# A change to a kernel

A Trainium2 kernel in Tile for eight cores. Each change is traced through the code before it is run; then its result is given, and at the end why.

## The inputs

From the reference program:

~~~python
D_MODEL = 1024
BATCH = 1
SEQ = 1024
DEPTH = 2
GRID_W = 64
CTX_LEN = 256
HEAD_DIM = 64
NA_HEADS = 6
NA_DIM = NA_HEADS * HEAD_DIM
NA_ROWS = 8
NA_COLS = 16
NA_QBLOCK = 16
NA_KSPAN = 32
HG_HEADS = 6
HG_DK = 64
HG_DV = 64
HG_DIM = HG_HEADS * HG_DV
HG_CHUNK = 64
CONV_DIM = 256
CONV_WIDTH = 3
MIX_DIM = NA_DIM + HG_DIM + CONV_DIM
N_EXPERTS = 16
EXPERT_DIM = 512
EC_CAPACITY_FACTOR = 2
ROPE_BASE = 10000.0
NORM_EPS = 1e-6
N_MOD = 6
kernel_name = 'hybrid_na_hgrn2_shortconv_ecmoe_dit'
_drawn_inputs = setup_float32
def setup_float32(seed: int = 0) -> dict:
    key = jax.random.key(0)
    ks = jax.random.split(key, 20)
    nrm = jax.random.normal
    d = D_MODEL
    in_cols = sum(_in_sizes())
    return {
        'x': nrm(ks[0], (BATCH, SEQ, d), jnp.float32),
        'c': nrm(ks[1], (BATCH, d), jnp.float32),
        'ctx': nrm(ks[2], (BATCH, CTX_LEN, d), jnp.float32),
        'c_ctx': nrm(ks[3], (d,), jnp.float32),
        'w_mod': nrm(ks[4], (DEPTH, d, N_MOD * d), jnp.float32) * (0.5 * d ** -0.5),
        'b_mod': 0.02 * nrm(ks[5], (DEPTH, N_MOD * d), jnp.float32),
        'norm1_w': 1.0 + 0.1 * nrm(ks[6], (DEPTH, d), jnp.float32),
        'w_in': nrm(ks[7], (DEPTH, d, in_cols), jnp.float32) * d ** -0.5,
        'na_q_norm': 1.0 + 0.1 * nrm(ks[8], (DEPTH, HEAD_DIM), jnp.float32),
        'na_k_norm': 1.0 + 0.1 * nrm(ks[9], (DEPTH, HEAD_DIM), jnp.float32),
        'na_rpb': 0.5 * nrm(ks[10], (DEPTH, NA_HEADS, 2 * NA_ROWS - 1, 2 * NA_COLS - 1), jnp.float32),
        'hg_lb_logits': nrm(ks[11], (2, DEPTH, HG_HEADS * HG_DK), jnp.float32),
        'hg_norm': 1.0 + 0.1 * nrm(ks[12], (DEPTH, HG_DV), jnp.float32),
        'conv_w': nrm(ks[13], (DEPTH, CONV_WIDTH, CONV_DIM), jnp.float32) * CONV_WIDTH ** -0.5,
        'w_out': nrm(ks[14], (DEPTH, MIX_DIM, d), jnp.float32) * MIX_DIM ** -0.5,
        'norm2_w': 1.0 + 0.1 * nrm(ks[15], (DEPTH, d), jnp.float32),
        'w_router': nrm(ks[16], (DEPTH, d, N_EXPERTS), jnp.float32) * d ** -0.5,
        'w_exp_gate': nrm(ks[17], (DEPTH, N_EXPERTS, d, EXPERT_DIM), jnp.float32) * d ** -0.5,
        'w_exp_up': nrm(ks[18], (DEPTH, N_EXPERTS, d, EXPERT_DIM), jnp.float32) * d ** -0.5,
        'w_exp_down': nrm(ks[19], (DEPTH, N_EXPERTS, EXPERT_DIM, d), jnp.float32) * EXPERT_DIM ** -0.5,
    }
def setup_float32(seed=0):
    import zlib
    import numpy as np
    out = dict(_drawn_inputs(seed))
    spreads = {}
    factors = {'ctx': 2.939, 'na_q_norm': 8.0, 'na_k_norm': 8.0, 'na_rpb': 6.267, 'hg_norm': 3.305}
    for name, (base, spread) in spreads.items():
        noise = np.random.default_rng([zlib.crc32(name.encode()), seed]).standard_normal(out[name].shape)
        drawn = base * np.exp(spread * noise) if base else spread * noise
        out[name] = jnp.asarray(drawn.astype(out[name].dtype))
    for name, factor in factors.items():
        out[name] = (out[name] * factor).astype(out[name].dtype)
    return out
def setup_inputs():
    return {k: jnp.asarray(v).astype(jnp.bfloat16) for k, v in setup_float32(0).items()}
~~~

## The kernel

This version passes the check below. Parts that the changes do not touch are left out, as marked.

~~~python
import numpy as np
import ml_dtypes
import concourse.bass as bass
from concourse import mybir
BF = mybir.dt.bfloat16
F32 = mybir.dt.float32
AF = mybir.ActivationFunctionType
ALU = mybir.AluOpType
AX = mybir.AxisListType
G8 = [list(range(8))]
T, C, TC = 128, 32, 160
RB = 4
NEG = -1e30
FMIN = float(np.exp(-9.0))
def _tap(nc, name, ap):
    pass
# ... lines 17 to 27 left out
def _tables():
    t = {}
    eye = np.eye(128, dtype=np.float32)
    rot = np.zeros((128, 128), np.float32)
# ... lines 32 to 35 left out
        rot[src, m] = -1.0 if blk % 2 == 0 else 1.0
    bones = np.kron(np.eye(2), np.ones((64, 64))).astype(np.float32) / 64.0
    mk = np.zeros((128, 2, 128), np.float32)
    s = np.arange(128)
    same = (s[:, None] // 32) == (s[None, :] // 32)
    mk[:, 0] = same & (s[:, None] <= s[None, :])
    mk[:, 1] = same & (s[:, None] >= s[None, :])
# ... lines 43 to 49 stand in the diff
    cnt = np.tile(128.0 * (7 - np.arange(8, dtype=np.float32)), (128, 1))
    t["cf"] = np.concatenate([eye, rot, cnt], axis=1)
    t["cbf"] = np.concatenate([t["cbf"], rst.astype(ml_dtypes.bfloat16)], axis=1)
    inv = 10000.0 ** (-np.arange(16, dtype=np.float32) / 16.0)
    pc = np.zeros((8, 128, 320 + 192), np.float32)
    nam = np.full((8, 128, 10, 64), NEG, np.float32)
    for c in range(8):
# ... lines 57 to 72 left out
        kb = min(max(c - 2, 0), 3)
        for q in range(128):
            r, col = 2 * c + q // 64, q % 64
            rs = min(max(r - 4, 0), 8)
# ... lines 77 to 83 stand in the diff
def kernel(tc, ins, outs):
    nc = tc.nc
    V, S, Gp, PE = nc.vector, nc.scalar, nc.gpsimd, nc.tensor
    tabs = {k: nc.inline_tensor(v, name="tab_" + k) for k, v in _tables().items()}
    pid = nc.partition_id()
    kb = (0xFE40 >> (pid * 2)) % 4
    def exch(items):
        with tc.collective(replica_groups=G8, shared_outs=[it[0] for it in items], sems=len(items)) as cc:
            incs = []
            for sem, (o, i, kind, pat) in zip(cc.sems, items):
                incs.append(cc.remote_dma_broadcast_einops(o, i, remote_sem=sem, **{kind: pat}))
            for sem, inc, it in zip(cc.sems, incs, items):
                cc.wait_inc(sem, inc, acquire=[it[0]])
    from contextlib import ExitStack
    es = ExitStack()
    with es:
        cp = es.enter_context(tc.sbuf_pool(name="cp", bufs=1))
        wp = es.enter_context(tc.sbuf_pool(name="wp", bufs=1))
        xp = es.enter_context(tc.sbuf_pool(name="xp", bufs=1))
        ps = es.enter_context(tc.psum_pool(name="ps", bufs=1))
        def b1(shape=(128, 512), dt=F32):
            return ps.tile(list(shape), dt, name="b1", tag="b1", bufs=4)
        def b2(shape=(128, 1024), dt=F32):
            return ps.tile(list(shape), dt, name="b2", tag="b2", bufs=2)
# ... lines 108 to 114 left out
        nam = cp.tile([128, 640], BF, name="nam")
# ... lines 116 to 119 left out
        eps = cp.tile([128, 1], F32, name="eps")
        bones1 = cp.tile([128, 1], BF, name="bones1")
        lb = cp.tile([128, 6], F32, name="lb")
        omlb = cp.tile([128, 6], F32, name="omlb")
        khat = cp.tile([128, 6, 4, 160], BF, name="khat")
        qbd = cp.tile([128, 6, 5, 4, 2, 8], BF, name="qbd")
# ... lines 126 to 131 stand in the diff
        identf, rot, rst = cf[:, 0:128], cf[:, 128:256], cbf[:, 2176:3136]
        cosT, sinT = pcs[:, 0:160], pcs[:, 160:320]
        segm = pcs[:, 320:512].rearrange("p (g d s) -> p g d s", g=2, d=6)
        rel1 = (0x02444468 >> (pid * 4)) % 16
        rp = nc.dram_tensor("rp", [2, 6, 26, 128], BF)
# ... lines 137 to 143 left out
        def load_mc(l, eng):
            mc = cp.tile([128, 2, 6, 8], F32, name="mc", tag="mc", bufs=2)
# ... lines 146 to 148 left out
        def ring(src, gate=None):
            w = wp.tile([128, 8, 384], BF, name="win", tag="win", bufs=RB)
            n = src.shape[2]
            if gate is not None:
                Gp.tensor_copy(w[0:1, 0, 0:1], gate)
            nc.sync.dma_start(out=w[:, :, 0:n], in_=src)
            return w
# ... lines 156 to 162 stand in the diff
            for i, ci in list(enumerate(WORD))[i0:i1]:
                out[ci] = ring(v_[:, :, ci * 384:(ci + 1) * 384], gate if i < RB else None)
            return out
        def load_wo(l):
            v_ = ins["w_out"][l].rearrange("(b p) n -> p b n", p=128)
# ... lines 168 to 186 left out
        with tc.manual_schedule(engines={ET.SP, ET.Activation, ET.DVE, ET.Pool, ET.PE}):
# ... lines 188 to 220 left out
            nc.scalar.dma_start(out=pcs[:], in_=tabs["pc"][bass.ds(pid, 1)].rearrange("a p f -> (a p) f"))
            nc.scalar.dma_start(out=rp[:].rearrange("l h r q -> (l h) (r q)"), in_=zt[:])
        load_win(0, None, RB, 10, wins[0])
        nc.scalar.dma_start(out=nam[:], in_=tabs["nam"][bass.ds(pid, 1)].rearrange("a p f -> (a p) f"))
        with nc.allow_non_contiguous_dma("small"):
# ... lines 226 to 231 stand in the diff
        V.tensor_tensor(lb[:], lb[:], omlb[:], ALU.add)
# ... lines 233 to 247 stand in the diff
                nc.scalar.dma_start(out=gr[:], in_=modd[l][0:1, lo:lo + 1024].to_broadcast([128, 1024]))
                if last:
                    return gr, None
# ... lines 251 to 272 stand in the diff
            with tc.sbuf_pool(name="ap%d" % l, bufs=1, reuse_waits="tile") as ap:
# ... lines 274 to 287 stand in the diff
                        ss = ap.tile([128, 1], F32, name="ss", tag="ss", bufs=2)
                        S.activation(xn[0:np_], xt[:], AF.Square, accum_out=ss[0:np_])
                        rstd_(ss[0:np_], ss[0:np_], 1.0 / 1024)
                        V.tensor_scalar(xn[0:np_], xt[:], ss[0:np_], None, ALU.mult)
                    for kk in range(2):
                        pt = b1()
# ... lines 294 to 296 left out
                        for k4 in range(4):
                            k = kk * 4 + k4
                            src = pt[:, k4 * np_:(k4 + 1) * np_]
                            dst = outs_[:, k, col0:col0 + np_]
# ... lines 301 to 309 left out
                def pfeat(ci, out):
                    w = wins[l][ci]
                    for b in range(3):
                        for k in range(8):
                            PE.matmul(out[:, b * 160:(b + 1) * 160], lhsT=w[:, k, b * 128:(b + 1) * 128], rhs=hT[:, k, :], start=(k == 0), stop=(k == 7), skip_group_check=True)
                def ptok(ci):
                    w = wins[l][ci]
                    pl, pc_ = b1(), b1()
                    for k in range(8):
                        PE.matmul(pl[:, 0:384], lhsT=hT[:, k, 0:128], rhs=w[:, k, :], start=(k == 0), stop=(k == 7))
# ... lines 320 to 368 stand in the diff
                zz = pz[:].rearrange("p (d f) -> p d f", d=2)[:, :, 0:480]
                gl = ap.tile([128, 960], F32, name="gl", tag="f960", bufs=4)
                sg = ap.tile([128, 960], F32, name="sg", tag="f960", bufs=4)
                S.activation(sg[:].rearrange("p (d f) -> p d f", d=2), zz, AF.Tanh, scale=0.5)
                kk_ = ap.tile([128, 960], BF, name="kk", tag="kk")
                if l == 0:
                    V.tensor_scalar(sg[:], sg[:], 0.5, 0.5, ALU.mult, ALU.add)
                else:
                    for d_ in range(6):
                        V.tensor_scalar(sg[:, d_ * 160:(d_ + 1) * 160], sg[:, d_ * 160:(d_ + 1) * 160], omlb[:, d_:d_ + 1], lb[:, d_:d_ + 1], ALU.mult, ALU.add)
                V.tensor_scalar(gl[:], sg[:], FMIN, None, ALU.max)
                S.activation(gl[:], gl[:], AF.Ln)
                Gp.tensor_scalar(kk_[:], sg[:], -1.0, 1.0, ALU.mult, ALU.add)
# ... lines 382 to 389 stand in the diff
                S.activation(i_l[:], pl[:, 0:384], AF.Copy)
                S.activation(i_c[:], pc_[0:32, 0:384], AF.Copy)
                for c in range(4):
                    Gp.tensor_copy(vbd[32 * c:32 * c + 32, :, c], i_l[32 * c:32 * c + 32, :].rearrange("p (h v) -> p h v", h=6))
                ph = b1()
                pfeat(3, ph)
                hq = ap.tile([128, 480], BF, name="hq")
# ... lines 397 to 441 stand in the diff
                Gp.tensor_tensor(v32(xi, 1), tot[1].to_broadcast([128, 15, 32]), v32(ee, 1), ALU.subtract)
                qin = ap.tile([128, 960], BF, name="qin")
                kbr = ap.tile([128, 960], BF, name="kbr", tag="h960", bufs=2)
                S.activation(qin[:, 0:480], pp[:, 0:480], AF.Exp)
                S.activation(qin[:, 480:960], xi[:, 480:960], AF.Exp)
# ... lines 447 to 463 left out
                S.activation(pcl[:], pcl[:], AF.Exp)
                qc = ap.tile([128, 6, 4, 32], BF, name="qc")
                Gp.tensor_tensor(qc[:], qin[:].rearrange("p (d c s) -> p d c s", d=6, c=5)[:, :, 0:4], pcl[:].unsqueeze(3).to_broadcast([128, 6, 4, 32]), ALU.mult)
                ptl = b1((128, 6, 128), BF)
                ptc = b1((32, 6, 128), BF)
# ... lines 469 to 476 stand in the diff
                for d2 in range(3):
                    pkv = b1()
                    for dd in range(2):
                        d_ = 2 * d2 + dd
                        for hh in range(2):
# ... lines 482 to 500 left out
                kvall = [ap.tile([128, 8, 6, 64], BF, name="kva%d" % g_, tag="k6", bufs=2) for g_ in range(2)]
# ... lines 502 to 515 left out
                bg = ap.tile([128, 2, 160], BF, name="bg")
                S.activation(u_s[:].rearrange("p b t -> p (b t)"), pb_[:, 160:480], AF.Copy)
                S.activation(bg[:].rearrange("p b t -> p (b t)"), pa[:, 0:320], AF.Copy)
                for b, src in ((0, pa[:, 320:480]), (1, pb_[:, 0:160])):
                    V.tensor_tensor(zp[:, b, 1:129], src[:, 0:128], u_s[:, b, 0:128], ALU.mult)
                    V.tensor_tensor(zp[:, b, 131:163], src[:, 128:160], u_s[:, b, 128:160], ALU.mult)
                zs = ap.tile([128, 2, 4], BF, name="zs")
                for i, col in enumerate((1, 128, 131, 162)):
# ... lines 524 to 551 stand in the diff
                    for dd in range(2):
                        d_ = 2 * d2 + dd
# ... lines 554 to 558 left out
                if not last:
                    pscc = b1()
                    for d_ in range(6):
                        o4 = pscc[0:32, d_ * 64:d_ * 64 + 64].rearrange("p (h b t) -> p h b t", h=2, b=4)
                        for b in range(4):
                            PE.matmul(o4[:, :, b], lhsT=khat[:, d_, b, 128:160], rhs=qbd[:, d_, 4, b], start=True, stop=True, skip_group_check=True)
# ... lines 565 to 570 stand in the diff
                        q3 = slice(3 * d_, 3 * d_ + 3)
                        for g_, pos in ((0, pl_), (1, pc2)):
# ... lines 573 to 589 left out
                    for d_ in range(2):
                        q3 = slice(3 * d_, 3 * d_ + 3)
                        plan = ((0, 8 if d_ == 0 else 0), (1, 0 if d_ == 0 else 8)) if tg == 0 else ((1, 0 if d_ == 0 else 8),)
                        for gi, (g_, pos) in enumerate(plan):
                            wk = ap.tile([128, 8, 3, 64], BF, name="wk", tag="f960", bufs=4)
                            eng = V if gi == 0 else Gp
# ... lines 596 to 598 left out
                    sc = ap.tile([128, 6, 64], BF, name="sc%d" % tg, tag="v_l" if tg == 0 else "sc1")
                    S.activation(sc[:].rearrange("p d v -> p (d v)"), pst[:, 0:384], AF.Copy)
                    return sc
                sc_l = core_state(0)
# ... lines 603 to 609 stand in the diff
                    pr, hh = h // 2, h % 2
                    rr = slice(64 * hh, 64 * hh + 64)
                    oc = slice(pr * 64, pr * 64 + 64)
# ... lines 613 to 637 left out
                for np_, p, mx, gs in outs_o:
# ... lines 639 to 641 left out
                    for hh in range(2):
                        S.activation(yv[:, hh], p[hh][0:np_, 0:192].rearrange("p (h v) -> p h v", h=3), AF.Square)
                    ms = ap.tile([128, 6], F32, name="ms", tag="ms", bufs=2)
                    V.tensor_reduce(ms[0:np_], y2, AX.X, ALU.add)
                    rstd_(ms[0:np_], ms[0:np_], 1.0 / 64)
# ... lines 647 to 680 stand in the diff
                _tap(nc, "mixk%d" % l, mixk[:])
                if not last:
                    pco = b1()
                    for hs in ((0, 1, 2, 3), (4, 5)):
                        n_ = len(hs) * 32
                        sp = b1()
                        for i, h in enumerate(hs):
                            pr, hh = h // 2, h % 2
                            rr = slice(64 * hh, 64 * hh + 64)
                            PE.matmul(sp[32 * i:32 * i + 32, 0:256], lhsT=qkT[rr, pr, 128:160], rhs=kct[rr, pr], start=True, stop=True, skip_group_check=True, tile_position=(64 * hh, 32 * i))
                        nm = ap.tile([128, 1], F32, name="nmc", tag="nm", bufs=3)
                        V.tensor_reduce(nm[0:n_], sp[0:n_, 0:256], AX.X, ALU.max)
                        V.tensor_scalar(nm[0:n_], nm[0:n_], -0.125, None, ALU.mult)
                        pb = ap.tile([128, 256], BF, name="pbc", tag="pbc", bufs=2)
# ... lines 695 to 726 left out
            with tc.sbuf_pool(name="ep%d" % l, bufs=1, reuse_waits="tile") as ap:
# ... lines 728 to 804 left out
                    at = ap.tile([16, 128], F32, name="at", tag="at", bufs=2)
# ... lines 806 to 954 left out
~~~

## The check

Each version is built for the chip and then run in the instruction-level simulator with its race detector on. The run must end, and the outputs must be finite and agree with the reference within bounds. A version can fail by a data race, a semaphore race, a deadlock, NaN or inf, wrong values, a read of memory that it has not written, or a refusal by the build. The simulator fills memory that was never written with NaN and refuses most reads of bytes that still belong to an earlier tile. Tile gives a tile its slot at its first write; tiles of one tag take their slots in the order in which the code first writes them, while other ready work may be reordered; a deadlock over slots is found when the kernel is built. The race detector takes semaphore waits and drains, with what follows from them, as order. Queue order serves between TensorE's matmuls and transposes, except in the row-tile case below; on another engine it does not order a compute instruction's write after an earlier compute instruction's read, whatever the distance. It also counts as data races, when nothing orders them, two engines on one PSUM bank and 32-partition quadrant, reads included; two matmuls from different row tiles of one tiling mode into one bank and quadrant; and two Pool instructions in which different Q7 cores both read or both write the same 16 partitions, the cores being counted from each operand's start partition. A wait on an engine's compute instruction covers its earlier compute instructions. Most reads of SBUF or PSUM bytes last written under another tensor's name are refused, padding included.

## Change 1, to the kernel above

~~~diff
--- before.py
+++ after.py
@@ -43,7 +43,7 @@
     gm = np.repeat(mk, 6, axis=1)
     iota = np.tile(np.arange(128, dtype=np.float32), (128, 1))
     thr = np.where(s[None, :] < s[:, None], -1e-37, 0.0).astype(np.float32)
-    flip = np.kron(np.eye(2), np.eye(64)[::-1]).astype(np.float32)
+    flip = 8.0 * np.kron(np.eye(2), np.eye(64)[::-1]).astype(np.float32)
     t["cbf"] = np.concatenate([eye, bones, gm.reshape(128, -1), iota, thr, flip], axis=1).astype(ml_dtypes.bfloat16)
     rst = np.ones((128, 960), np.float32)
     rst[:, ::32] = 0
@@ -77,7 +77,7 @@
             w0 = min(max(col - 8, 0), 48)
             for j in range(10):
                 if rs <= 2 * kb + j < rs + 8:
-                    nam[c, q // 64 * 64 + 63 - q % 64, j, w0:w0 + 16] = 0
+                    nam[c, q, j, w0:w0 + 16] = 0
     t["pc"] = pc
     t["nam"] = nam.reshape(8, 128, 640).astype(ml_dtypes.bfloat16)
     return t
@@ -126,6 +126,12 @@
         vbd = cp.tile([128, 6, 4, 64], BF, name="vbd")
         zp = cp.tile([128, 2, 164], BF, name="zp")
         zed = cp.tile([128, 10, 8], BF, name="zed")
+        nw = cp.tile([128, 2, 2, 8], BF, name="nw")
+        qkw = cp.tile([128, 2, 2], BF, name="qkw")
+        cw_ = cp.tile([128, 2, 3, 2], BF, name="cw")
+        hgw2 = cp.tile([128, 128], BF, name="hgw2")
+        rws = cp.tile([128, 2, 2, 128], F32, name="rws")
+        cosws = cp.tile([128, 2, 2, 160], F32, name="cosws")
         identb, bones = cbf[:, 0:128], cbf[:, 128:256]
         gmask = cbf[:, 256:256 + 1536]
         iota, thr, flip = cbf[:, 1792:1920], cbf[:, 1920:2048], cbf[:, 2048:2176]
@@ -156,7 +162,7 @@
         def load_wm(l):
             v_ = ins["w_mod"][l].rearrange("(p k) n -> p k n", k=8)
             return [ring(v_[:, :, 384 * hf:384 * hf + 384]) for hf in range(2)]
-        WORD = [1, 0, 2, 4, 5, 6, 3, 8, 9, 7]
+        WORD = [4, 5, 1, 0, 2, 6, 3, 8, 9, 7]
         def load_win(l, gate=None, i0=0, i1=10, out=None):
             v_ = ins["w_in"][l].rearrange("(p k) n -> p k n", k=8)
             out = {} if out is None else out
@@ -226,6 +232,20 @@
             for d_ in range(2):
                 for l in range(2):
                     nc.scalar.dma_start(out=lg[:, d_, l], in_=ins["hg_lb_logits"][d_, l].rearrange("(b p) -> p b", p=128))
+            for l in range(2):
+                nc.scalar.dma_start(out=nw[:, l, 0], in_=ins["norm1_w"][l].rearrange("(p k) -> p k", k=8))
+                nc.scalar.dma_start(out=nw[:, l, 1], in_=ins["norm2_w"][l].rearrange("(p k) -> p k", k=8))
+                for n, nm in enumerate(("na_q_norm", "na_k_norm")):
+                    for hf in range(2):
+                        nc.scalar.dma_start(out=qkw[64 * hf:64 * hf + 64, l, n:n + 1], in_=ins[nm][l].unsqueeze(1))
+                for j in range(3):
+                    nc.scalar.dma_start(out=cw_[:, l, j], in_=ins["conv_w"][l, j].rearrange("(b p) -> p b", p=128))
+        nc.scalar.dma_start(out=hgw2[:], in_=ins["hg_norm"][:].rearrange("l v -> (l v)").unsqueeze(0).to_broadcast([128, 128]))
+        V.tensor_scalar(hgw2[:], hgw2[:], 0.5, None, ALU.mult)
+        for l in range(2):
+            for n in range(2):
+                V.tensor_scalar(rws[:, l, n], rot, qkw[:, l, n:n + 1], None, ALU.mult)
+                V.tensor_scalar(cosws[:, l, n], cosT, qkw[:, l, n:n + 1], None, ALU.mult)
         V.tensor_tensor(lbd[:].rearrange("p (d b) -> p d b", d=2), lg[:, :, 1], lg[:, :, 0], ALU.subtract)
         sigmoid_(lb[:], lbd[:])
         V.tensor_scalar(omlb[:], lb[:], -0.5, 0.5, ALU.mult, ALU.add)
@@ -233,15 +253,11 @@
         for l in range(2):
             last = l == 1
             nt = T if last else TC
-            lp = es.enter_context(tc.sbuf_pool(name="lp%d" % l, bufs=1)) if False else None
             mc = mcs[l]
-            nw = cp.tile([128, 2, 8], BF, name="nw")
-            nc.scalar.dma_start(out=nw[:, 0], in_=ins["norm1_w"][l].rearrange("(p k) -> p k", k=8))
-            nc.scalar.dma_start(out=nw[:, 1], in_=ins["norm2_w"][l].rearrange("(p k) -> p k", k=8))
             aco = cp.tile([128, 2, 2, 8], F32, name="aco")
             for n in range(2):
                 for v in range(2):
-                    V.scalar_tensor_tensor(aco[:, n, v], mc[:, v, 3 * n + 1], 1.0, nw[:, n], ALU.add, ALU.mult)
+                    V.scalar_tensor_tensor(aco[:, n, v], mc[:, v, 3 * n + 1], 1.0, nw[:, l, n], ALU.add, ALU.mult)
             def gate_rows(pool, n):
                 lo = 2048 + 3072 * n
                 gr = pool.tile([128, 1024], F32, name="gr", tag="r4", bufs=2)
@@ -251,22 +267,7 @@
                 grc = pool.tile([32, 1024], F32, name="grc", tag="r4", bufs=2)
                 nc.scalar.dma_start(out=grc[:], in_=modd[l][1:2, lo:lo + 1024].to_broadcast([32, 1024]))
                 return gr, grc
-            qkw = cp.tile([128, 2], BF, name="qkw")
-            cw = cp.tile([128, 3, 2], BF, name="cw")
-            with nc.allow_non_contiguous_dma("small"):
-                for n, nm in enumerate(("na_q_norm", "na_k_norm")):
-                    for hf in range(2):
-                        nc.scalar.dma_start(out=qkw[64 * hf:64 * hf + 64, n:n + 1], in_=ins[nm][l].unsqueeze(1))
-                for j in range(3):
-                    nc.scalar.dma_start(out=cw[:, j], in_=ins["conv_w"][l, j].rearrange("(b p) -> p b", p=128))
-            hgw = cp.tile([128, 64], BF, name="hgw")
-            nc.scalar.dma_start(out=hgw[:], in_=ins["hg_norm"][l:l + 1, :].to_broadcast([128, 64]))
-            Gp.tensor_scalar(hgw[:], hgw[:], 0.5, None, ALU.mult)
-            rw = cp.tile([128, 2, 128], F32, name="rw")
-            cosw = cp.tile([128, 2, 160], F32, name="cosw")
-            for n in range(2):
-                V.tensor_scalar(rw[:, n], rot, qkw[:, n:n + 1], None, ALU.mult)
-                V.tensor_scalar(cosw[:, n], cosT, qkw[:, n:n + 1], None, ALU.mult)
+            rw, cosw, cw, hgw = rws[:, l], cosws[:, l], cw_[:, l], hgw2[:, 64 * l:64 * l + 64]
             ex, exd = [], []
             for e in range(2):
                 ex.append((xp.tile([128, 8, 512], BF, name="wg%d" % e, tag="wg%d" % e), xp.tile([128, 8, 512], BF, name="wu%d" % e, tag="wu%d" % e)))
@@ -274,14 +275,13 @@
                 wos = load_wo(l)
                 if not last:
                     wm1 = load_wm(1)
-                bias = ap.tile([128, 6, 640], BF, name="bias")
-                for h3 in range(2):
-                    toe = ap.tile([128, 3, 640], BF, name="toe", tag="X")
-                    for hf in range(2):
-                        for hi in range(3):
-                            v_ = bass.AP(rp[:].tensor, (6 * l + 3 * h3 + hi) * 26 * 128, [[1, 64], [128, 26], [1, 64]])
-                            nc.sync.dma_start(out=toe[64 * hf:64 * hf + 64, hi].rearrange("p (j q) -> p j q", j=10), in_=v_[:, bass.ds(rel1 + (1 - hf), 10), :])
-                    V.scalar_tensor_tensor(bias[:, 3 * h3:3 * h3 + 3], toe[:], 8.0, nam[:].unsqueeze(1).to_broadcast([128, 3, 640]), ALU.mult, ALU.add)
+                def load_toe():
+                    toe = ap.tile([128, 6, 640], BF, name="toe", tag="toe")
+                    for h in range(6):
+                        for hf in range(2):
+                            v_ = bass.AP(rp[:].tensor, (6 * l + h) * 26 * 128, [[1, 64], [128, 26], [1, 64]])
+                            nc.sync.dma_start(out=toe[64 * hf:64 * hf + 64, h].rearrange("p (j q) -> p j q", j=10), in_=v_[:, bass.ds(rel1 + (1 - hf), 10), :])
+                    return toe
                 def norm_T(xt, np_, col0, n, v, outs_, xn=None):
                     if xn is None:
                         xn = ap.tile([128, 1024], F32, name="xn", tag="r4", bufs=2)
@@ -320,49 +320,6 @@
                     for k in range(8):
                         PE.matmul(pc_[0:32, 0:384], lhsT=hT[:, k, 128:160], rhs=w[:, k, :], start=(k == 0), stop=(k == 7))
                     return pl, pc_
-                raw = ap.tile([128, 6, 160], F32, name="raw", tag="f960", bufs=4)
-                sq = ap.tile([128, 6, 160], BF, name="sq", tag="h960", bufs=2)
-                for n, ci in ((1, 1), (0, 0)):
-                    p = b1()
-                    pfeat(ci, p)
-                    S.activation(raw[:, 3 * n:3 * n + 3].rearrange("p b t -> p (b t)"), p[:, 0:480], AF.Copy)
-                    S.activation(sq[:, 3 * n:3 * n + 3].rearrange("p b t -> p (b t)"), p[:, 0:480], AF.Square)
-                pms, prt = b2(), b2()
-                for n in (1, 0):
-                    PE.matmul(pms[:, n * 512:n * 512 + 480], lhsT=bones, rhs=sq[:, 3 * n:3 * n + 3], start=True, stop=True)
-                    PE.matmul(prt[:, n * 512:n * 512 + 480], lhsT=rw[:, n], rhs=raw[:, 3 * n:3 * n + 3], start=True, stop=True)
-                rs = ap.tile([128, 2, 480], F32, name="rs", tag="f960", bufs=4)
-                S.activation(rs[:], pms[:].rearrange("p (n f) -> p n f", n=2)[:, :, 0:480], AF.Ln, bias=eps[:])
-                S.activation(rs[:], rs[:], AF.Exp, scale=-0.5)
-                t2 = ap.tile([128, 2, 3, 160], F32, name="t2", tag="f960", bufs=4)
-                Gp.tensor_tensor(raw[:].rearrange("p (n b) t -> p n b t", n=2), raw[:].rearrange("p (n b) t -> p n b t", n=2), cosw[:].unsqueeze(2).to_broadcast([128, 2, 3, 160]), ALU.mult)
-                for n in range(2):
-                    V.tensor_tensor(t2[:, n], prt[:, n * 512:n * 512 + 480].rearrange("p (b t) -> p b t", b=3), sinT.unsqueeze(1).to_broadcast([128, 3, 160]), ALU.mult)
-                V.tensor_tensor(t2[:].rearrange("p n b t -> p (n b t)"), t2[:].rearrange("p n b t -> p (n b t)"), raw[:].rearrange("p b t -> p (b t)"), ALU.add)
-                qkT = ap.tile([128, 6, 160], BF, name="qkT")
-                V.tensor_tensor(qkT[:].rearrange("p b t -> p (b t)"), t2[:].rearrange("p n b t -> p (n b t)"), rs[:].rearrange("p n f -> p (n f)"), ALU.mult)
-                _tap(nc, "qkT%d" % l, qkT[:])
-                pl, pc_ = ptok(2)
-                v_l = ap.tile([128, 384], BF, name="v_l", tag="v_l")
-                v_c = ap.tile([32, 384], BF, name="v_c", tag="v_c")
-                S.activation(v_l[:], pl[:, 0:384], AF.Copy)
-                V.tensor_copy(v_c[:], pc_[0:32, 0:384])
-                kall = ap.tile([128, 3, 1024], BF, name="kall", tag="k6", bufs=2)
-                kct = ap.tile([128, 3, 256], BF, name="kct")
-                vall = ap.tile([128, 8, 384], BF, name="vall", tag="k6", bufs=2)
-                vcd = nc.dram_tensor("vcd%d" % l, [256, 384], BF)
-                exch([
-                    (kall[:], qkT[:, 3:6, 0:128], "repeat", "R p b t -> S p b (R t)"),
-                    (kct[:], qkT[:, 3:6, 128:160], "repeat", "R p b t -> S p b (R t)"),
-                    (vcd[:], v_c[:], "repeat", "R p f -> S (R p) f"),
-                    (vall[:], v_l[:], "repeat", "R p f -> S p R f"),
-                ])
-                vct = ap.tile([128, 2, 384], BF, name="vct")
-                nc.gpsimd.dma_start(out=vct[:], in_=vcd[:].rearrange("(j p) f -> p j f", p=128))
-                kwin = ap.tile([128, 3, 640], BF, name="kwin")
-                vwin = ap.tile([128, 5, 384], BF, name="vwin")
-                V.tensor_copy(kwin[:], kall[:, :, bass.ds(kb * 128, 640)])
-                V.tensor_copy(vwin[:], vall[:, bass.ds(kb, 5), :])
                 pz = b2()
                 pfeat(4, pz[:, 0:512])
                 pfeat(5, pz[:, 512:1024])
@@ -382,8 +339,52 @@
                 pp = ap.tile([128, 960], F32, name="pp", tag="f960", bufs=4)
                 V.tensor_tensor_scan(pp[:], rst, gl[:], 0.0, ALU.mult, ALU.add)
                 ee = ap.tile([128, 960], F32, name="ee", tag="f960", bufs=4)
-                Gp.tensor_tensor(ee[:], pp[:], gl[:], ALU.subtract)
+                V.tensor_tensor(ee[:, 480:960], pp[:, 480:960], gl[:, 480:960], ALU.subtract)
+                V.tensor_tensor(ee[:, 0:480:8], pp[:, 0:480:8], gl[:, 0:480:8], ALU.subtract)
                 _tap(nc, "pp%d" % l, pp[:])
+                qkf = ap.tile([128, 4, 480], F32, name="qkf", tag="toe")
+                sq = ap.tile([128, 2, 480], BF, name="sq", tag="h960", bufs=2)
+                rs = ap.tile([128, 2, 480], F32, name="rs", tag="X")
+                qkT = ap.tile([128, 6, 160], BF, name="qkT")
+                v3 = lambda a: a.rearrange("p (b t) -> p b t", b=3)
+                def qk_part(n, ci):
+                    raw, t2 = qkf[:, 2 * n], qkf[:, 2 * n + 1]
+                    p = b1()
+                    pfeat(ci, p)
+                    S.activation(raw, p[:, 0:480], AF.Copy)
+                    S.activation(sq[:, n], p[:, 0:480], AF.Square)
+                    pms, prt = b1(), b1()
+                    PE.matmul(pms[:, 0:480], lhsT=bones, rhs=sq[:, n], start=True, stop=True)
+                    PE.matmul(prt[:, 0:480], lhsT=rw[:, n], rhs=raw, start=True, stop=True)
+                    S.activation(rs[:, n], pms[:, 0:480], AF.Ln, bias=eps[:])
+                    Gp.tensor_tensor(v3(raw), v3(raw), cosw[:, n].unsqueeze(1).to_broadcast([128, 3, 160]), ALU.mult)
+                    V.tensor_tensor(v3(t2), v3(prt[:, 0:480]), sinT.unsqueeze(1).to_broadcast([128, 3, 160]), ALU.mult)
+                    V.tensor_tensor(t2, t2, raw, ALU.add)
+                def qk_fin(n):
+                    S.activation(rs[:, n], rs[:, n], AF.Exp, scale=-0.5)
+                    V.tensor_tensor(qkT[:, 3 * n:3 * n + 3].rearrange("p b t -> p (b t)"), qkf[:, 2 * n + 1], rs[:, n], ALU.mult)
+                qk_part(1, 1)
+                qk_part(0, 0)
+                qk_fin(1)
+                qk_fin(0)
+                _tap(nc, "qkT%d" % l, qkT[:])
+                pl, pc_ = ptok(2)
+                v_l = ap.tile([128, 384], BF, name="v_l", tag="v_l")
+                v_c = ap.tile([32, 384], BF, name="v_c", tag="v_c")
+                S.activation(v_l[:], pl[:, 0:384], AF.Copy)
+                V.tensor_copy(v_c[:], pc_[0:32, 0:384])
+                kall = ap.tile([128, 3, 1024], BF, name="kall", tag="k6", bufs=2)
+                kct = ap.tile([128, 3, 256], BF, name="kct")
+                vall = ap.tile([128, 8, 384], BF, name="vall", tag="k6", bufs=2)
+                vcd = nc.dram_tensor("vcd%d" % l, [256, 384], BF)
+                exch([
+                    (kall[:], qkT[:, 3:6, 0:128], "repeat", "R p b t -> S p b (R t)"),
+                    (kct[:], qkT[:, 3:6, 128:160], "repeat", "R p b t -> S p b (R t)"),
+                    (vcd[:], v_c[:], "repeat", "R p f -> S (R p) f"),
+                    (vall[:], v_l[:], "repeat", "R p f -> S p R f"),
+                ])
+                vct = ap.tile([128, 2, 384], BF, name="vct")
+                nc.gpsimd.dma_start(out=vct[:], in_=vcd[:].rearrange("(j p) f -> p j f", p=128))
                 pl, pc_ = ptok(6)
                 i_l = ap.tile([128, 384], BF, name="i_l")
                 i_c = ap.tile([32, 384], BF, name="i_c")
@@ -397,45 +398,6 @@
                 S.activation(hq[:], ph[:, 0:480], AF.Copy, scale=0.125)
                 def v32(t_, d_):
                     return t_[:, 480 * d_:480 * d_ + 480].rearrange("p (c s) -> p c s", s=32)
-                k4 = kk_[:].rearrange("p (d c s) -> p d c s", d=6, c=5)
-                for d_ in range(2):
-                    X = ap.tile([128, 1200], F32, name="X", tag="X")
-                    Y = ap.tile([128, 1200], BF, name="Y", tag="Y")
-                    o_ = 0
-                    regs = []
-                    for b in range(4):
-                        n = 8 * (b + 1) if d_ == 0 else 32 - 8 * b
-                        dst = X[:, o_:o_ + 15 * n].rearrange("p (c s) -> p c s", s=n)
-                        eng = Gp if b % 2 else V
-                        if d_ == 0:
-                            ref = v32(ee, 0)[:, :, 8 * b:8 * b + 1].to_broadcast([128, 15, n])
-                            eng.tensor_tensor(dst, ref, v32(pp, 0)[:, :, 0:n], ALU.subtract)
-                            k0 = 0
-                        else:
-                            ref = v32(pp, 1)[:, :, 8 * b + 7:8 * b + 8].to_broadcast([128, 15, n])
-                            eng.tensor_tensor(dst, v32(ee, 1)[:, :, 8 * b:32], ref, ALU.subtract)
-                            k0 = 8 * b
-                        regs.append((b, n, o_, k0))
-                        o_ += 15 * n
-                    S.activation(Y[:], X[:], AF.Exp)
-                    for b, n, o_, k0 in regs:
-                        eng = Gp if b % 2 == 0 else V
-                        eng.tensor_tensor(
-                            khat[:, 3 * d_:3 * d_ + 3, b].rearrange("p d (c s) -> p d c s", c=5)[:, :, :, k0:k0 + n],
-                            Y[:, o_:o_ + 15 * n].rearrange("p (d c s) -> p d c s", d=3, c=5),
-                            k4[:, 3 * d_:3 * d_ + 3, :, k0:k0 + n], ALU.mult)
-                xq = ap.tile([128, 960], F32, name="xq", tag="f960", bufs=4)
-                v8 = lambda t_, d_: t_[:, 480 * d_:480 * d_ + 480].rearrange("p (c s) -> p c s", s=8)
-                V.tensor_tensor(v8(xq, 0), v8(pp, 0), v8(ee, 0)[:, :, 0:1].to_broadcast([128, 60, 8]), ALU.subtract)
-                V.tensor_tensor(v8(xq, 1), v8(pp, 1)[:, :, 7:8].to_broadcast([128, 60, 8]), v8(ee, 1), ALU.subtract)
-                qe = ap.tile([128, 960], BF, name="qe", tag="h960", bufs=2)
-                S.activation(qe[:], xq[:], AF.Exp)
-                for hh in range(2):
-                    r = slice(64 * hh, 64 * hh + 64)
-                    V.tensor_tensor(
-                        qbd[r].rearrange("p d c b h t -> p (d c b) h t")[:, :, hh].rearrange("p (d q) t -> p d q t", d=2),
-                        qe[r].rearrange("p (d q t) -> p d q t", d=2, t=8),
-                        hq[r].rearrange("p (q t) -> p q t", t=8).unsqueeze(1).to_broadcast([64, 2, 60, 8]), ALU.mult)
                 tot = [v32(pp, d_)[:, :, 31:32] for d_ in range(2)]
                 xi = ap.tile([128, 960], F32, name="xi", tag="f960", bufs=4)
                 V.tensor_tensor(v32(xi, 0), tot[0].to_broadcast([128, 15, 32]), v32(pp, 0), ALU.subtract)
@@ -469,8 +431,8 @@
                 for d_ in range(6):
                     PE.transpose(ptl[:, d_], kbr[:, d_ * 160:d_ * 160 + 128], identb)
                     PE.transpose(ptc[0:32, d_], kbr[:, d_ * 160 + 128:d_ * 160 + 160], identb)
-                kl = ap.tile([128, 6, 128], BF, name="kl")
-                kc = ap.tile([32, 6, 128], BF, name="kc")
+                kl = ap.tile([128, 6, 128], BF, name="kl", tag="kl")
+                kc = ap.tile([32, 6, 128], BF, name="kc", tag="kc")
                 V.tensor_copy(kl[:], ptl[:])
                 S.activation(kc[:], ptc[0:32], AF.Copy)
                 kv = ap.tile([128, 6, 4, 64], F32, name="kv", tag="k6", bufs=2)
@@ -524,28 +486,55 @@
                     Gp.tensor_copy(zs[:, :, i], zp[:, :, col])
                 zrcv = ap.tile([128, 8, 8], BF, name="zrcv")
                 exch([(zrcv[:], zs[:].rearrange("p b i -> p (b i)"), "repeat", "R p f -> S p R f")])
-                V.tensor_copy(zed[:, 1:9], zrcv[:])
-                zsel = ap.tile([128, 3, 2, 4], BF, name="zsel")
-                V.tensor_copy(zsel[:], zed[:, bass.ds(pid, 3)].rearrange("p r (b i) -> p r b i", b=2))
-                for i, (col, sl_, e_) in enumerate(((0, 0, 1), (129, 2, 0), (130, 0, 3), (163, 2, 2))):
-                    Gp.tensor_copy(zp[:, :, col], zsel[:, sl_, :, e_])
-                mixT = ap.tile([128, 8, 160], BF, name="mixT")
-                for b in range(2):
-                    ya = ap.tile([128, 162], F32, name="ya", tag="ya", bufs=2)
-                    V.tensor_scalar(ya[:], zp[:, b, 1:163], cw[:, 1, b:b + 1], None, ALU.mult)
-                    V.scalar_tensor_tensor(ya[:], zp[:, b, 0:162], cw[:, 0, b:b + 1], ya[:], ALU.mult, ALU.add)
-                    V.scalar_tensor_tensor(ya[:], zp[:, b, 2:164], cw[:, 2, b:b + 1], ya[:], ALU.mult, ALU.add)
-                    V.tensor_tensor(mixT[:, 6 + b, 0:128], ya[:, 0:128], bg[:, b, 0:128], ALU.mult)
-                    V.tensor_tensor(mixT[:, 6 + b, 128:160], ya[:, 130:162], bg[:, b, 128:160], ALU.mult)
                 pl, pc_ = ptok(7)
                 gsil = []
                 for np_, p in ((128, pl), (32, pc_)) if not last else ((128, pl),):
                     sgm = ap.tile([128, 384], F32, name="sgm", tag="sgm", bufs=2)
                     S.activation(sgm[0:np_], p[0:np_, 0:384], AF.Tanh, scale=0.5)
                     V.scalar_tensor_tensor(sgm[0:np_], sgm[0:np_], 1.0, p[0:np_, 0:384], ALU.add, ALU.mult)
-                    gs = ap.tile([128, 6, 64], F32, name="gs%d" % np_, tag="gs%d" % np_)
+                    gs = ap.tile([128, 6, 64], F32, name="gs%d" % np_, tag="kl" if np_ == 128 else "gs32")
                     Gp.tensor_tensor(gs[0:np_], sgm[0:np_].rearrange("p (h v) -> p h v", h=6), hgw[0:np_].unsqueeze(1).to_broadcast([np_, 6, 64]), ALU.mult)
                     gsil.append(gs)
+                toe = load_toe()
+                k4 = kk_[:].rearrange("p (d c s) -> p d c s", d=6, c=5)
+                for d_ in range(2):
+                    X = ap.tile([128, 1200], F32, name="X", tag="X")
+                    Y = ap.tile([128, 1200], BF, name="Y", tag="Y")
+                    o_ = 0
+                    regs = []
+                    for b in range(4):
+                        n = 8 * (b + 1) if d_ == 0 else 32 - 8 * b
+                        dst = X[:, o_:o_ + 15 * n].rearrange("p (c s) -> p c s", s=n)
+                        eng = Gp if b % 2 else V
+                        if d_ == 0:
+                            ref = v32(ee, 0)[:, :, 8 * b:8 * b + 1].to_broadcast([128, 15, n])
+                            eng.tensor_tensor(dst, ref, v32(pp, 0)[:, :, 0:n], ALU.subtract)
+                            k0 = 0
+                        else:
+                            ref = v32(pp, 1)[:, :, 8 * b + 7:8 * b + 8].to_broadcast([128, 15, n])
+                            eng.tensor_tensor(dst, v32(ee, 1)[:, :, 8 * b:32], ref, ALU.subtract)
+                            k0 = 8 * b
+                        regs.append((b, n, o_, k0))
+                        o_ += 15 * n
+                    S.activation(Y[:], X[:], AF.Exp)
+                    for b, n, o_, k0 in regs:
+                        eng = Gp if b % 2 == 0 else V
+                        eng.tensor_tensor(
+                            khat[:, 3 * d_:3 * d_ + 3, b].rearrange("p d (c s) -> p d c s", c=5)[:, :, :, k0:k0 + n],
+                            Y[:, o_:o_ + 15 * n].rearrange("p (d c s) -> p d c s", d=3, c=5),
+                            k4[:, 3 * d_:3 * d_ + 3, :, k0:k0 + n], ALU.mult)
+                xq = ap.tile([128, 960], F32, name="xq", tag="f960", bufs=4)
+                v8 = lambda t_, d_: t_[:, 480 * d_:480 * d_ + 480].rearrange("p (c s) -> p c s", s=8)
+                V.tensor_tensor(v8(xq, 0), v8(pp, 0), v8(ee, 0)[:, :, 0:1].to_broadcast([128, 60, 8]), ALU.subtract)
+                V.tensor_tensor(v8(xq, 1), v8(pp, 1)[:, :, 7:8].to_broadcast([128, 60, 8]), v8(ee, 1), ALU.subtract)
+                qe = ap.tile([128, 960], BF, name="qe", tag="h960", bufs=2)
+                S.activation(qe[:], xq[:], AF.Exp)
+                for hh in range(2):
+                    r = slice(64 * hh, 64 * hh + 64)
+                    V.tensor_tensor(
+                        qbd[r].rearrange("p d c b h t -> p (d c b) h t")[:, :, hh].rearrange("p (d q) t -> p d q t", d=2),
+                        qe[r].rearrange("p (d q t) -> p d q t", d=2, t=8),
+                        hq[r].rearrange("p (q t) -> p q t", t=8).unsqueeze(1).to_broadcast([64, 2, 60, 8]), ALU.mult)
                 ptb = ap.tile([128, 6, 2, 128], BF, name="ptb")
                 for d2 in range(3):
                     pscr = b1()
@@ -565,6 +554,41 @@
                     ptcc_ = ap.tile([32, 384], BF, name="ptcc", tag="v_c")
                     ptcc = ptcc_[:].rearrange("p (d t) -> p d t", t=32)
                     V.tensor_tensor(ptcc, pscc[0:32, 0:384].rearrange("p (d t) -> p d t", t=32), gmask[0:32].rearrange("p (d t) -> p d t", t=128)[:, :, 0:32], ALU.mult)
+                kwin = ap.tile([128, 3, 640], BF, name="kwin")
+                vwin = ap.tile([128, 5, 384], BF, name="vwin")
+                Gp.tensor_copy(kwin[:], kall[:, :, bass.ds(kb * 128, 640)])
+                V.tensor_copy(vwin[:], vall[:, bass.ds(kb, 5), :])
+                pno = b1()
+                sums = ap.tile([128, 6], F32, name="sums")
+                def na_head(h):
+                    pr, hh = h // 2, h % 2
+                    rr = slice(64 * hh, 64 * hh + 64)
+                    sp = b2()
+                    q_ = qkT[rr, pr, 0:128]
+                    PE.matmul(sp[:, 0:512], lhsT=q_, rhs=kwin[rr, pr, 0:512], start=True, stop=False, skip_group_check=True)
+                    PE.matmul(sp[:, 512:640], lhsT=q_, rhs=kwin[rr, pr, 512:640], start=True, stop=False, skip_group_check=True)
+                    for n0, n1 in ((0, 512), (512, 640)):
+                        PE.matmul(sp[:, n0:n1], lhsT=flip, rhs=toe[:, h, n0:n1], start=False, stop=False, skip_group_check=True)
+                        PE.matmul(sp[:, n0:n1], lhsT=identb, rhs=nam[:, n0:n1], start=False, stop=True, skip_group_check=True)
+                    PE.matmul(sp[:, 640:896], lhsT=q_, rhs=kct[rr, pr], start=True, stop=True, skip_group_check=True)
+                    nm = ap.tile([128, 1], F32, name="nm", tag="nm", bufs=3)
+                    mx_i = V.tensor_reduce(nm[:], sp[:, 0:896], AX.X, ALU.max)
+                    V.tensor_scalar(nm[:], nm[:], -0.125, None, ALU.mult)
+                    pb = ap.tile([128, 896], BF, name="pb", tag="pb", bufs=2)
+                    S.activation(pb[:], sp[:, 0:896], AF.Exp, scale=0.125, bias=nm[:], accum_out=sums[:, h:h + 1])
+                    ptp = b1((128, 7, 128), BF)
+                    for j in range(7):
+                        PE.transpose(ptp[:, j], pb[:, j * 128:(j + 1) * 128], identb)
+                    pt = ap.tile([128, 7, 128], BF, name="pt", tag="pt", bufs=2)
+                    if h % 2:
+                        V.tensor_copy(pt[:], ptp[:])
+                    else:
+                        S.activation(pt[:], ptp[:], AF.Copy)
+                    for j in range(7):
+                        vv = vwin[:, j, h * 64:h * 64 + 64] if j < 5 else vct[:, j - 5, h * 64:h * 64 + 64]
+                        PE.matmul(pno[:, h * 64:h * 64 + 64], lhsT=pt[:, j], rhs=vv, start=(j == 0), stop=(j == 6), skip_group_check=True)
+                for h in range(3):
+                    last_na = na_head(h)
                 def core_state(tg):
                     wl = ap.tile([128, 6, 16], F32, name="wl", tag="wl", bufs=2)
                     for d_, (pl_, pc2) in ((0, (8, 0)), (1, (0, 8))):
@@ -603,7 +627,7 @@
                 _tap(nc, "sc%d" % l, sc_l[:])
                 sc_c = core_state(1) if not last else None
                 mixk = ap.tile([128, 768], BF, name="mixk", tag="summ")
-                mixc = ap.tile([32, 768], BF, name="mixc")
+                mixc = ap.tile([32, 768], BF, name="mixc", tag="kc")
                 po = [b1(), b1()]
                 for h in range(6):
                     hc = slice(h * 64, h * 64 + 64)
@@ -647,34 +671,21 @@
                     for hh in range(2):
                         V.tensor_tensor(yv[:, hh], p[hh][0:np_, 0:192].rearrange("p (h v) -> p h v", h=3), ms[0:np_, hh::2].unsqueeze(2).to_broadcast([np_, 3, 64]), ALU.mult)
                     V.tensor_tensor(mx[0:np_, 384:768].rearrange("p (h v) -> p h v", h=6), y2, gs[0:np_], ALU.mult)
-                pno = b1()
-                sums = ap.tile([128, 6], F32, name="sums")
-                for h in range(6):
-                    pr, hh = h // 2, h % 2
-                    rr = slice(64 * hh, 64 * hh + 64)
-                    sp = b2()
-                    q_ = qkT[rr, pr, 0:128]
-                    PE.matmul(sp[:, 0:512], lhsT=q_, rhs=kwin[rr, pr, 0:512], start=True, stop=False, skip_group_check=True)
-                    PE.matmul(sp[:, 512:640], lhsT=q_, rhs=kwin[rr, pr, 512:640], start=True, stop=False, skip_group_check=True)
-                    PE.matmul(sp[:, 0:512], lhsT=flip, rhs=bias[:, h, 0:512], start=False, stop=True, skip_group_check=True)
-                    PE.matmul(sp[:, 512:640], lhsT=flip, rhs=bias[:, h, 512:640], start=False, stop=True, skip_group_check=True)
-                    PE.matmul(sp[:, 640:896], lhsT=q_, rhs=kct[rr, pr], start=True, stop=True, skip_group_check=True)
-                    nm = ap.tile([128, 1], F32, name="nm", tag="nm", bufs=3)
-                    V.tensor_reduce(nm[:], sp[:, 0:896], AX.X, ALU.max)
-                    V.tensor_scalar(nm[:], nm[:], -0.125, None, ALU.mult)
-                    pb = ap.tile([128, 896], BF, name="pb", tag="pb", bufs=2)
-                    S.activation(pb[:], sp[:, 0:896], AF.Exp, scale=0.125, bias=nm[:], accum_out=sums[:, h:h + 1])
-                    ptp = b1((128, 7, 128), BF)
-                    for j in range(7):
-                        PE.transpose(ptp[:, j], pb[:, j * 128:(j + 1) * 128], identb)
-                    pt = ap.tile([128, 7, 128], BF, name="pt", tag="pt", bufs=2)
-                    if h % 2:
-                        V.tensor_copy(pt[:], ptp[:])
-                    else:
-                        S.activation(pt[:], ptp[:], AF.Copy)
-                    for j in range(7):
-                        vv = vwin[:, j, h * 64:h * 64 + 64] if j < 5 else vct[:, j - 5, h * 64:h * 64 + 64]
-                        PE.matmul(pno[:, h * 64:h * 64 + 64], lhsT=pt[:, j], rhs=vv, start=(j == 0), stop=(j == 6), skip_group_check=True)
+                V.tensor_copy(zed[:, 1:9], zrcv[:])
+                zsel = ap.tile([128, 3, 2, 4], BF, name="zsel")
+                V.tensor_copy(zsel[:], zed[:, bass.ds(pid, 3)].rearrange("p r (b i) -> p r b i", b=2))
+                for i, (col, sl_, e_) in enumerate(((0, 0, 1), (129, 2, 0), (130, 0, 3), (163, 2, 2))):
+                    Gp.tensor_copy(zp[:, :, col], zsel[:, sl_, :, e_])
+                mixT = ap.tile([128, 8, 160], BF, name="mixT")
+                for b in range(2):
+                    ya = ap.tile([128, 162], F32, name="ya", tag="ya", bufs=2)
+                    V.tensor_scalar(ya[:], zp[:, b, 1:163], cw[:, 1, b:b + 1], None, ALU.mult)
+                    V.scalar_tensor_tensor(ya[:], zp[:, b, 0:162], cw[:, 0, b:b + 1], ya[:], ALU.mult, ALU.add)
+                    V.scalar_tensor_tensor(ya[:], zp[:, b, 2:164], cw[:, 2, b:b + 1], ya[:], ALU.mult, ALU.add)
+                    V.tensor_tensor(mixT[:, 6 + b, 0:128], ya[:, 0:128], bg[:, b, 0:128], ALU.mult)
+                    V.tensor_tensor(mixT[:, 6 + b, 128:160], ya[:, 130:162], bg[:, b, 128:160], ALU.mult)
+                for h in range(3, 6):
+                    na_head(h)
                 rsm = ap.tile([128, 6], F32, name="rsm")
                 V.reciprocal(rsm[:], sums[:])
                 V.tensor_tensor(mixk[:, 0:384].rearrange("p (h v) -> p h v", h=6), pno[:, 0:384].rearrange("p (h v) -> p h v", h=6), rsm[:].unsqueeze(2).to_broadcast([128, 6, 64]), ALU.mult)
~~~

### Trace

1. Diff, in order.
- Tables: `flip` is scaled by 8; `nam` rows lose their reversal.
- New constants in `cp`: `nw`, `qkw`, `cw_`, `hgw2`, `rws`, `cosws`, each holding both layers, filled in the prologue; the per-layer tiles go.
- `WORD` becomes `[4, 5, 1, 0, 2, 6, 3, 8, 9, 7]` (tag `win`, 4 slots).
- `bias` goes; `load_toe` fills `[128, 6, 640]` under tag `toe`.
- The q/k block moves behind the gates: `qkf` (tag `toe`), `rs` (tag `X`), PSUM `b1` in place of `b2`.
- `ee` is written in full for direction 1, at every eighth column for direction 0.
- `khat`, `xq`, `qe`, `qbd` move after `gs`; `gs128` joins `kl`, `mixc` joins `kc`.
- `kwin`/`vwin` copies move behind `kv` and `kvall` (tag `k6`, 2 slots).
- Attention becomes `na_head`, three heads before the state and three after; the conv tail moves late.

2. Bias arithmetic. Old: `bias` at row p held 8·toe + nam with nam stored at row 63−q, then flipped. New: `lhsT=flip` gives 8·toe at row 63−q for output q, and `lhsT=identb, rhs=nam` gives nam[q]. For q=0, flip selects row 63; for q=64 it selects row 127; for q=127, row 64. Both agree with the old sum. Factor 8 and −1e30 are finite in bf16; 0·(−1e30) is −0, so no NaN arises. Equal.

3. PSUM bits in `sp`. Bank 0 takes columns 0:512, bank 1 takes 512:896. `start=True` on 0:512 and 512:640, then flip and identity accumulate. Then `sp[:, 640:896]` starts in bank 1 and clears its bits. Does it hurt 512:640? The Trainium skill's PSUM page says that a first matmul clears bits and not data, and group 512:640 has already had its last add. `pno`: head h starts at column 64h after head h−1 has finished all seven adds, so cleared bits harm no open group; the later heads 3 to 5 do the same.

4. Direction 0 of `ee`: written columns 0, 8, ..., 472. Readers: `v32(ee, 0)[:, :, 8 * b:8 * b + 1]` reads 32c+8b: 0, 8, 16, 24, ..., 472 for c=14, b=3. `v8(ee, 0)[:, :, 0:1]` reads 8c. Line 442 reads `v32(ee, 1)`, written in full. Every printed read lands on a written column. Lines 447 to 463 are left out; direction 0's printed `xi` and `qin` do not need `ee`.

5. Tag `f960`, 4 slots: `gl`, `sg`, `pp`, `ee` fill it. `xi` needs a release: `gl` ends at the scan and the `ee` subtractions, `sg` at `kk_`. `pp` and `ee` now live until `xq`, so two slots rotate for `xi` and `xq`; `wk` comes after `xq`. `xi` itself ends at the exponentials. No wait turns on a later tile.

6. Tags `toe`, `X`, `h960`, `kl`, `kc`. `qkf` is 4·480·4 = 7680 bytes, `toe` 6·640·2 = 7680. `qkf` parts 0 to 3 are all written before their reads: raw by the Copy activation, t2 by the sine product. `toe` DMAs come after `qk_fin` in code, with its reads finished first by the slot release. `rs` is 3840 of `X`'s 4800 bytes; `X` writes 15·(8+16+24+32) = 1200 elements before `AF.Exp` reads 1200, so no byte of `rs` is read as `X`. `h960` order is `sq`, `kbr`, `qe`: `qe` takes `sq`'s slot after the `pms` matmuls. `kl` 1536 bytes against `gs128` 6·64·4 = 1536; the kv matmuls come earlier in code. `mixc` against `kc`: 1536 each, `kc` consumed likewise.

7. Tag `k6`, 2 slots: `kall` 0, `vall` 1, and then `kv` is first written before the code reaches `Gp.tensor_copy(kwin[:], kall...)`. Is that a cycle? `kv` waits for the release of `kall` or `vall`, which wait for the `kwin` and `vwin` copies. The `kwin` copy needs only the exchange and `kwin`'s own tag; nothing in it depends on `kv` or `kvall`. The printed `manual_schedule` block ends before `load_win(0, None, RB, ...)`, at the outer indentation, so the scheduler may issue this ready copy ahead of the parked `kv` write. `vwin` has the same independence. The chain is long but not circular.

8. Tag `b1`, 4 slots. `qk_part` takes p, pms, prt; each drains through ACT or DVE without needing a later tile. `pms` is read only by ACT, `prt` only by DVE, and `p` only by ACT, so no two readers meet on a bank. `pno` now stays live across `core_state` and `po`: 1 + 2 = 3, one left. Lines 613 to 637 are left out; should the context part take two more, readers of `po` in the `outs_o` loop depend on `po` alone and can release it. Then heads 3 to 5 need one for `ptp`. No cycle shown.

9. Ring. Use order is 4, 5, 1, 0, 2, 6, 3, then 7 last, with the conv words 8, 9 between; the conv projections are left out. `WORD` follows that order, so load i+4 waits on word i, which is used earlier.

10. Constants and views. `nw`, `qkw` (64 rows per half, two halves), `cw_` and `hgw2` (128 = 2·64 columns) are wholly DMA-written before `rws`, `cosws` and `aco` read them. `rws` reads `rot` and `cosws` reads `cosT`, whose `pcs` load precedes. `hgw` is columns 64l:64l+64 and already halved. Shapes: `cosw[:, n].unsqueeze(1)` broadcasts to [128, 3, 160], matching `v3(raw)`. New Pool operands (`raw`, `kwin`) are all SBUF, so the rule against GpSimd in PSUM holds. `prt` is the only PSUM input of its DVE instruction.

11. Conv tail. `zs` is taken from the inner columns before the exchange; edge columns 0, 129, 130, 163 are written by Pool before `ya` reads 0:164. `mixT` is created later, but its printed writers are later too.

12. Space. `cp` grows about 2.5 KiB (rws +1024, cosws +1280, hgw2 +128, small rest). `ap` trades `bias` 7680 for `toe` 7680 and saves two 1536-byte tiles. The attention phase is roughly even; the total of the expert phase cannot be formed.

13. Weighing. No printed line gives wrong values, an unwritten read or an unordered access. The riskiest new access is the first write of `kv` in `k6` while `kall` and `vall` are still to be copied; it closes on the `kwin` or the `vwin` copy, each of which depends on the exchange alone. Second comes `pno`'s long hold on `b1`, with hidden context lines. The forecast is a pass, with a remaining doubt about slots and space.

Verdict before the run: it passes the check (chance of passing: 69 in 100).

### Result

The version passed the check.

## Why change 1 passed

A near version deadlocked:

~~~text
concourse.bass_interp.DeadlockException: Deadlock detected!
Tile t2_459 (needed by I-461, InstTensorTensor from kernel.py::361) is waiting for a slot of tag 'f960' of pool 'ap0' (bufs=4); all of that tag's slots are held by ee_391, pp_389, raw_394, rs_456.
Tile win_286 (needed by I-287, InstDMACopy from kernel.py::160) is waiting for a slot of tag 'win' (without tag= or offset=, a tile's tag is its name) of pool 'wp' (bufs=4); all of that tag's slots are held by win_228, win_230, win_232, win_284.
If the tiles on a line above must be live at the same time, raise bufs= for their tag or give some of them another tag.
[cut]
~~~

From that version to this one (the hunks that bear on the fault; one other is left out):

~~~diff
--- before.py
+++ after.py
@@ -163,5 +163,5 @@
             v_ = ins["w_mod"][l].rearrange("(p k) n -> p k n", k=8)
             return [ring(v_[:, :, 384 * hf:384 * hf + 384]) for hf in range(2)]
-        WORD = [1, 0, 2, 4, 5, 6, 3, 8, 9, 7]
+        WORD = [4, 5, 1, 0, 2, 6, 3, 8, 9, 7]
         def load_win(l, gate=None, i0=0, i1=10, out=None):
             v_ = ins["w_in"][l].rearrange("(p k) n -> p k n", k=8)
@@ -276,10 +276,11 @@
                 if not last:
                     wm1 = load_wm(1)
-                toe = ap.tile([128, 6, 640], BF, name="toe")
                 def load_toe():
+                    toe = ap.tile([128, 6, 640], BF, name="toe", tag="toe")
                     for h in range(6):
                         for hf in range(2):
                             v_ = bass.AP(rp[:].tensor, (6 * l + h) * 26 * 128, [[1, 64], [128, 26], [1, 64]])
                             nc.sync.dma_start(out=toe[64 * hf:64 * hf + 64, h].rearrange("p (j q) -> p j q", j=10), in_=v_[:, bass.ds(rel1 + (1 - hf), 10), :])
+                    return toe
                 def norm_T(xt, np_, col0, n, v, outs_, xn=None):
                     if xn is None:
@@ -342,25 +343,29 @@
                 V.tensor_tensor(ee[:, 0:480:8], pp[:, 0:480:8], gl[:, 0:480:8], ALU.subtract)
                 _tap(nc, "pp%d" % l, pp[:])
-                raw = ap.tile([128, 6, 160], F32, name="raw", tag="f960", bufs=4)
-                sq = ap.tile([128, 6, 160], BF, name="sq", tag="h960", bufs=2)
-                for n, ci in ((1, 1), (0, 0)):
+                qkf = ap.tile([128, 4, 480], F32, name="qkf", tag="toe")
+                sq = ap.tile([128, 2, 480], BF, name="sq", tag="h960", bufs=2)
+                rs = ap.tile([128, 2, 480], F32, name="rs", tag="X")
+                qkT = ap.tile([128, 6, 160], BF, name="qkT")
+                v3 = lambda a: a.rearrange("p (b t) -> p b t", b=3)
+                def qk_part(n, ci):
+                    raw, t2 = qkf[:, 2 * n], qkf[:, 2 * n + 1]
                     p = b1()
                     pfeat(ci, p)
-                    S.activation(raw[:, 3 * n:3 * n + 3].rearrange("p b t -> p (b t)"), p[:, 0:480], AF.Copy)
-                    S.activation(sq[:, 3 * n:3 * n + 3].rearrange("p b t -> p (b t)"), p[:, 0:480], AF.Square)
-                pms, prt = b2(), b2()
-                for n in (1, 0):
-                    PE.matmul(pms[:, n * 512:n * 512 + 480], lhsT=bones, rhs=sq[:, 3 * n:3 * n + 3], start=True, stop=True)
-                    PE.matmul(prt[:, n * 512:n * 512 + 480], lhsT=rw[:, n], rhs=raw[:, 3 * n:3 * n + 3], start=True, stop=True)
-                rs = ap.tile([128, 2, 480], F32, name="rs", tag="f960", bufs=4)
-                S.activation(rs[:], pms[:].rearrange("p (n f) -> p n f", n=2)[:, :, 0:480], AF.Ln, bias=eps[:])
-                S.activation(rs[:], rs[:], AF.Exp, scale=-0.5)
-                t2 = ap.tile([128, 2, 3, 160], F32, name="t2", tag="f960", bufs=4)
-                Gp.tensor_tensor(raw[:].rearrange("p (n b) t -> p n b t", n=2), raw[:].rearrange("p (n b) t -> p n b t", n=2), cosw.unsqueeze(2).to_broadcast([128, 2, 3, 160]), ALU.mult)
-                for n in range(2):
-                    V.tensor_tensor(t2[:, n], prt[:, n * 512:n * 512 + 480].rearrange("p (b t) -> p b t", b=3), sinT.unsqueeze(1).to_broadcast([128, 3, 160]), ALU.mult)
-                V.tensor_tensor(t2[:].rearrange("p n b t -> p (n b t)"), t2[:].rearrange("p n b t -> p (n b t)"), raw[:].rearrange("p b t -> p (b t)"), ALU.add)
-                qkT = ap.tile([128, 6, 160], BF, name="qkT")
-                V.tensor_tensor(qkT[:].rearrange("p b t -> p (b t)"), t2[:].rearrange("p n b t -> p (n b t)"), rs[:].rearrange("p n f -> p (n f)"), ALU.mult)
+                    S.activation(raw, p[:, 0:480], AF.Copy)
+                    S.activation(sq[:, n], p[:, 0:480], AF.Square)
+                    pms, prt = b1(), b1()
+                    PE.matmul(pms[:, 0:480], lhsT=bones, rhs=sq[:, n], start=True, stop=True)
+                    PE.matmul(prt[:, 0:480], lhsT=rw[:, n], rhs=raw, start=True, stop=True)
+                    S.activation(rs[:, n], pms[:, 0:480], AF.Ln, bias=eps[:])
+                    Gp.tensor_tensor(v3(raw), v3(raw), cosw[:, n].unsqueeze(1).to_broadcast([128, 3, 160]), ALU.mult)
+                    V.tensor_tensor(v3(t2), v3(prt[:, 0:480]), sinT.unsqueeze(1).to_broadcast([128, 3, 160]), ALU.mult)
+                    V.tensor_tensor(t2, t2, raw, ALU.add)
+                def qk_fin(n):
+                    S.activation(rs[:, n], rs[:, n], AF.Exp, scale=-0.5)
+                    V.tensor_tensor(qkT[:, 3 * n:3 * n + 3].rearrange("p b t -> p (b t)"), qkf[:, 2 * n + 1], rs[:, n], ALU.mult)
+                qk_part(1, 1)
+                qk_part(0, 0)
+                qk_fin(1)
+                qk_fin(0)
                 _tap(nc, "qkT%d" % l, qkT[:])
                 pl, pc_ = ptok(2)
~~~

The place most easily broken is tag `f960`, `bufs=4`. In the printed code it is first written in the order `sg`, `gl`, `pp`, `ee`, `xi`, `xq`, later `wk`. `gl` ends with the `ee` subtractions and `sg` with `kk_`, so `xi` and `xq` get slots while `pp` and `ee` stay live. The line that keeps this right is `qkf = ap.tile([128, 4, 480], F32, name="qkf", tag="toe")`, with `rs` under tag `X`.

The near version put `raw`, `rs` and `t2` in `f960`. Its message names the holders as `ee_391, pp_389, raw_394, rs_456`, with `t2_459` waiting. `raw` is freed by the add into `t2`, and `rs` by the product with `t2`. `pp` and `ee` are freed only after `xq` is written, and `xq` is in the same tag behind `t2`. That is a cycle. The rule (first writes of a tag follow code order) is the checker's; the four slots come from code and message. In the kernel before the change, `raw`, `rs` and `t2` preceded `gl`, so `pp` and `ee` did not exist yet.

The second message line concerns `win`; separately, `WORD` there began `1, 0, 2` although words 4 and 5 are used first, and now load order follows use. Whether that line alone would stop the build was not run. Nothing reached a chip.

The trace in hindsight. Step 5 decided it: the `f960` order without the q/k tiles, with `gl` and `sg` freeing slots for `xi` and `xq`. It never says that moving the q/k tiles to `toe` and `X` is what makes this possible, and step 13 ranks `k6` and `pno` above it. Step 9 covers the ring order. Recounted: 7680 bytes each for `qkf` and `toe`, 1200 elements of `X`, and 2480 bytes of growth in `cp` before padding.

Steps 8 and 9 rest partly on left-out lines (context part, conv projections), and step 12 leaves the expert phase unsummed. The pass settles the doubts over `k6`, `b1` and space for the build.

To carry over. When a block is moved between the first write and the last read of long-lived tiles, list its tag's first writes in the new order and check that each waiting tile's slot is freed by work that does not need a later tile of that tag; check load order against use order for the weight ring too.
